# A change to a kernel

A Trainium2 kernel in raw Bass. Each change is traced through the code before it is run; then its result is given, and at the end why.

## The inputs

From the reference program:

~~~python
D_MODEL = 1024
BATCH = 1
SEQ = 1024
DEPTH = 1
ATT_HEADS = 8
ATT_KV_HEADS = 2
ATT_GROUP = ATT_HEADS // ATT_KV_HEADS
ATT_HEAD_DIM = 64
WINDOW = 128
ATT_BLOCK = 128
ROPE_THETA = 500000.0
ROPE_DIM = ATT_HEAD_DIM // 4
DN_HEADS = 4
DN_KEY_DIM = 128
DN_VAL_DIM = 128
DN_CONV = 4
DN_CHUNK = 64
ATT_Q_W = ATT_HEADS * ATT_HEAD_DIM
ATT_KV_W = ATT_KV_HEADS * ATT_HEAD_DIM
DN_QK_W = DN_HEADS * DN_KEY_DIM
DN_V_W = DN_HEADS * DN_VAL_DIM
DN_QKV_W = 2 * DN_QK_W + DN_V_W
MIX_W = ATT_Q_W + DN_V_W
IN_W = ATT_Q_W + 2 * ATT_KV_W + DN_QKV_W + DN_V_W + 2 * DN_HEADS
IN_SPLITS = (ATT_Q_W,
             ATT_Q_W + ATT_KV_W,
             ATT_Q_W + 2 * ATT_KV_W,
             ATT_Q_W + 2 * ATT_KV_W + DN_QKV_W,
             ATT_Q_W + 2 * ATT_KV_W + DN_QKV_W + DN_V_W,
             ATT_Q_W + 2 * ATT_KV_W + DN_QKV_W + DN_V_W + DN_HEADS)
PEER_HEADS = 8
PEER_KEYS = 128
PEER_EXPERTS = PEER_KEYS * PEER_KEYS
PEER_QDIM = 256
PEER_HALF = PEER_QDIM // 2
def setup_inputs(seed: int = 0):
    key = jax.random.key(seed)
    ks = jax.random.split(key, 17)
    f32 = jnp.float32
    def nrm(k, shape, scale):
        return jax.random.normal(k, shape, f32) * scale
    def gain(k, shape):
        return 1.0 + 0.02 * jax.random.normal(k, shape, f32)
    return {
        'x': nrm(ks[0], (BATCH, SEQ, D_MODEL), 1.0),
        'norm1_w': gain(ks[1], (DEPTH, D_MODEL)),
        'w_in': nrm(ks[2], (DEPTH, D_MODEL, IN_W), D_MODEL ** -0.5),
        'att_q_norm': gain(ks[3], (DEPTH, ATT_HEAD_DIM)),
        'att_k_norm': gain(ks[4], (DEPTH, ATT_HEAD_DIM)),
        'att_sinks': nrm(ks[5], (DEPTH, ATT_HEADS), 0.5),
        'dn_conv_w': nrm(ks[6], (DEPTH, DN_CONV, DN_QKV_W), DN_CONV ** -0.5),
        'dn_A_log': jnp.log(jax.random.uniform(ks[7], (DEPTH, DN_HEADS), f32, 1.0, 16.0)),
        'dn_dt_bias': 1.0 + 0.1 * jax.random.normal(ks[8], (DEPTH, DN_HEADS), f32),
        'dn_out_norm': gain(ks[9], (DEPTH, DN_VAL_DIM)),
        'w_out': nrm(ks[10], (DEPTH, MIX_W, D_MODEL), MIX_W ** -0.5),
        'norm2_w': gain(ks[11], (DEPTH, D_MODEL)),
        'peer_w_query': nrm(ks[12], (DEPTH, D_MODEL, PEER_HEADS * PEER_QDIM), D_MODEL ** -0.5),
        'peer_sub_keys1': nrm(ks[13], (DEPTH, PEER_KEYS, PEER_HALF), PEER_HALF ** -0.5),
        'peer_sub_keys2': nrm(ks[14], (DEPTH, PEER_KEYS, PEER_HALF), PEER_HALF ** -0.5),
        'peer_expert_down': nrm(ks[15], (DEPTH, PEER_EXPERTS, D_MODEL), D_MODEL ** -0.5),
        'peer_expert_up': nrm(ks[16], (DEPTH, PEER_EXPERTS, D_MODEL), PEER_HEADS ** -0.5),
    }
def setup_inputs(seed=0):
    import zlib
    import numpy as np
    out = dict(_drawn_inputs(seed))
    spreads = {}
    factors = {'att_q_norm': 6.416,
     'att_k_norm': 6.986,
     'att_sinks': 200.0,
     'dn_dt_bias': 37.891,
     'dn_out_norm': 9.298,
     'dn_A_log': 4.795,
     'norm2_w': 9.699}
    for name, (base, spread) in spreads.items():
        noise = np.random.default_rng([zlib.crc32(name.encode()), seed]).standard_normal(out[name].shape)
        drawn = base * np.exp(spread * noise) if base else spread * noise
        out[name] = jnp.asarray(drawn.astype(out[name].dtype))
    for name, factor in factors.items():
        out[name] = (out[name] * factor).astype(out[name].dtype)
    return out
~~~

## The kernel

This version passes the check below. Parts that the changes do not touch are left out, as marked.

~~~python
from contextlib import ExitStack
import numpy as np
import concourse.bass as bass
from concourse import mybir
F32 = mybir.dt.float32
U32 = mybir.dt.uint32
ALU = mybir.AluOpType
ACT = mybir.ActivationFunctionType
AX = mybir.AxisListType
P = 128
SEQ, D = 1024, 1024
TILES, KT = SEQ // P, D // P
AH, KVH, HD, ROPE = 8, 2, 64, 16
DH, DK, CONV = 4, 128, 4
QK_W = (AH + KVH) * HD
# ... lines 16 to 18 left out
IN_W = BETA0 + 2 * DH
CH = 512
N_IN, N_OUT, N_QRY = -(-IN_W // CH), D // CH, 4
CHUNKS = N_IN + N_OUT + N_QRY
PH, NKEY, TOPK = 8, 128, 16
SLOTS = PH * TOPK
EPS = 1e-6
LEVELS = 7
RING = 8
DOT_LEAD = 8
DIAG_LEAD = 4
HALF = SLOTS // 2
NW = 2
DIAGS = 16
NEG = -1e30
R_QK, R_DT, R_AL, R_SINK, R_DNW, R_N2 = 0, QK_W, QK_W + DH, QK_W + 2 * DH, QK_W + 2 * DH + AH, QK_W + 2 * DH + AH + DK
R_W = R_N2 + D
C_ID, C_ONE, C_TRI, C_LEV = 0, P, 2 * P, 3 * P
C_M0 = C_LEV + LEVELS * P
C_M1 = C_M0 + 2 * P
C_IOTA = C_M1 + 2 * P
C_EPS = C_IOTA + TOPK
# ... lines 41 to 47 stand in the diff
        self.sem, self.n = sem, n
    def upto(self, t, k):
        return t * self.n + k
def chunk_cols(c):
    return min(CH, IN_W - c * CH) if c < N_IN else CH
def build(nc, x_rope, weights, experts_down, experts_up, rows, cols, consts, out):
    with ExitStack() as ctx:
        def sb(name, shape, dt=F32):
            return ctx.enter_context(nc.sbuf_tensor(name, shape, dt))
        def sem(name):
            return ctx.enter_context(nc.semaphore(name))
        def steps(name, n):
            return Steps(sem(name), n)
# ... lines 61 to 67 left out
        hT = sb("hT", [P, KT, P])
        proj = sb("proj", [P, IN_W])
# ... lines 70 to 72 left out
        bufA = sb("bufA", [P, 2048])
        bufB = sb("bufB", [P, 2048])
        st = sb("st", [P, 96])
# ... lines 76 to 80 left out
        mix = sb("mix", [P, D])
        x2 = sb("x2", [P, D])
        h2 = sb("h2", [P, D])
        x2c = sb("x2c", [P, D])
# ... lines 85 to 91 stand in the diff
        gsum = sb("gsum", [P, 2, PH])
        idx = sb("idx", [P, SLOTS], U32)
        idxc = sb("idxc", [P, SLOTS], U32)
        idxu = sb("idxu", [P, SLOTS], U32)
        gatesc = sb("gatesc", [P, SLOTS])
        dots = sb("dots", [P, SLOTS])
        act_s = sb("act_s", [P, SLOTS])
        wgt = sb("wgt", [P, SLOTS])
        diag = sb("diag", [P, DIAGS, P])
        W = ctx.enter_context(nc.psum_tensor("W", [P, 6, 512], F32))
# ... lines 102 to 104 left out
        iota16 = cst[:, C_IOTA:C_IOTA + TOPK]
        eps = cst[:, C_EPS:C_EPS + 1]
        norm1 = col[:, K_N1:K_N1 + KT]
        convw = col[:, K_CONV:K_CONV + CONV * 12].rearrange("p (i b) -> p i b", i=CONV)
        keysT = col[:, K_KEYS:K_KEYS + 2 * NKEY].rearrange("p (s k) -> p s k", s=2)
# ... lines 110 to 120 left out
        qk = yflat[:, 0:QK_W]
        qk2 = yflat[:, QK_W:2 * QK_W].rearrange("p (n d) -> p n d", d=HD)
        rope_c = yflat[:, 2 * QK_W:2 * QK_W + 160].rearrange("p (n s e) -> p n s e", s=2, e=8)
        rope_s = ya[:, 0:2, 0:80].rearrange("p s (n e) -> p n s e", e=8)
        qs_s, ktok, o_sq = yb[:, 0:4, :], yb[:, 4:8, :], yb[:, 8:12, :]
        kd = ktok
        o_dn = ya[:, 0:4, :]
# ... lines 128 to 134 stand in the diff
        out_sb = mix
        def bank(b, n=4):
            return W[:, b, :].rearrange("p (n i) -> p n i", n=n)
        def flat(ap):
            return ap.rearrange("p a b -> p (a b)")
        def over_last(ap, n):
            return ap.unsqueeze(2).broadcast_to([P, ap.shape[1], n])
        def over_mid(ap, n):
            return ap.unsqueeze(1).broadcast_to([P, n, ap.shape[1]])
        consts_in = sem("consts_in")
        x_in = sem("x_in")
        w_in = [sem(f"w_in{i}") for i in range(NW)]
# ... lines 147 to 150 left out
        N1 = steps("norm1_step", 6)
        MM = steps("chunk_mm", CHUNKS)
        MV = steps("window_moved", 1)
        EV = steps("chunk_out", N_IN + N_QRY)
        AT = steps("att_step", 19)
        PT = steps("probs_t", 5)
        DN = steps("dn_step", 16)
        GT = steps("gate_step", 21)
        SG = steps("silu_gate", 1)
        CO = steps("core_step", 18)
        LV = steps("level_step", 4 * LEVELS)
        LM = steps("level_mask", LEVELS)
# ... lines 163 to 169 stand in the diff
        down_free = sem("down_free")
        gelu_done = sem("gelu_done")
        wgt_done = sem("wgt_done")
        diag_done = sem("diag_done")
        up_free = sem("up_free")
        out_ready = sem("out_ready")
        stored = sem("stored")
# ... lines 177 to 179 left out
        def interleaved(eng, segments, slots, lead=0, hand=lambda t: None, final=lambda u, t: None):
            assert len(segments) == len(SEG_SLOTS)
            for seg in segments:
                seg(0)
            hand(0)
            slots(0, 0, lead)
            final(None, 0)
            with eng.Fori(1, TILES) as t:
                k = lead
                for seg, n in zip(segments, SEG_SLOTS):
                    seg(t)
                    slots(t - 1, min(k, SLOTS), min(k + n, SLOTS))
                    k += n
                hand(t)
                slots(t, 0, lead)
                final(t - 1, t)
            slots(TILES - 1, lead, SLOTS)
            final(TILES - 1, None)
        @block.sync
        def _(sp):
# ... lines 200 to 218 stand in the diff
            for reg in (tile_no, late_no, down_no, up_no):
                pool.reg_mov(reg, DIAGS - RING if reg is up_no else 0)
            def wait_next(sem_, reg):
                pool.reg_add(reg, reg, 1)
                pool.wait_ge(consts_in, 48)
                pool.wait_ge(sem_, reg)
# ... lines 225 to 248 left out
        def _(pe):
            pe.wait_ge(consts_in, 48)
            pe.sem_inc(up_free, DIAGS)
            def chunk(t, c, dst, src):
                pe.wait_ge(w_in[c % NW], t * PER_W + 16 * (c // NW + 1))
                n = chunk_cols(c)
                wc = wring[:, c % NW, 0:KT * n].rearrange("p (k n) -> p k n", k=KT)
                for k in range(KT):
                    last = pe.matmul(dst[:, 0:n], src[:, k, :], wc[:, k, :], start=k == 0, stop=k == KT - 1)
                last.then_inc(MM.sem, 1)
            def transposes(dst, blocks):
                for j, b in enumerate(blocks):
                    last = pe.transpose(dst[:, j, :], b, ident)
# ... lines 262 to 280 stand in the diff
                    last = transposes(bank(2 + g), [proj[:, DN0 + P * b:DN0 + P * b + P]
                                                    for b in range(4 * g, 4 * g + 4)])
                last.then_inc(DN.sem, 1)
                pe.wait_ge(AT.sem, AT.upto(t, 8))
                transposes(bank(0), [flat(qk2[:, 2 * j:2 * j + 2, :]) for j in range(4)])
                pe.transpose(W[:, 1, 0:P], flat(qk2[:, AH:AH + KVH, :]), ident).then_inc(AT.sem, 1)
            def scores_seg(t):
                pe.wait_ge(AT.sem, AT.upto(t, 11))
# ... lines 289 to 294 left out
                last.then_inc(AT.sem, 1)
            def pv_seg(t):
                pe.wait_ge(AT.sem, AT.upto(t, 17))
# ... lines 298 to 309 left out
            def qk_norm_seg(t):
# ... lines 311 to 317 left out
            def decay_seg(t):
                pe.wait_ge(PT.sem, PT.upto(t, 5))
                pe.wait_ge(GT.sem, GT.upto(t, 14))
                pe.matmul(W[:, 0, 0:DH], tri, gs[:, 13, :], start=True, stop=True).then_inc(GT.sem, 1)
# ... lines 322 to 324 left out
            def core_a(t):
# ... lines 326 to 340 left out
            def level(m):
                def seg(t):
                    pe.wait_ge(LM.sem, LM.upto(t, m + 1))
                    if m:
                        pe.wait_ge(LV.sem, LV.upto(t, 4 * m))
                    else:
                        pe.wait_ge(CO.sem, CO.upto(t, 4))
                    for hh in range(DH):
                        last = pe.matmul(bank(2)[:, hh, :], lm[:, m % 2, hh, :], inv[:, hh, :], start=True, stop=True)
                    last.then_inc(LV.sem, 1)
                    pe.wait_ge(LV.sem, LV.upto(t, 4 * m + 2))
                    for hh in range(DH):
                        last = pe.matmul(bank(4)[:, hh, :], yy[:, hh, :], invT[:, hh, :], start=True, stop=True)
                    if m < LEVELS - 1:
                        for hh in range(DH):
                            last = pe.matmul(bank(3)[:, hh, :], invT[:, hh, :], yy[:, hh, :], start=True, stop=True)
                    last.then_inc(LV.sem, 1)
                return seg
            def core_b(t):
                pe.wait_ge(LV.sem, LV.upto(t, 4 * LEVELS))
# ... lines 361 to 367 left out
                    last = pe.matmul(bank(4)[:, hh, :], kd[:, hh, :], vn[:, hh, :], start=True, stop=True)
                last.then_inc(CO.sem, 1)
            def mix_seg(t):
# ... lines 371 to 405 stand in the diff
                if k0 == 0:
                    pe.wait_ge(handed_late, u + 1)
                for k in range(k0, k1):
                    pe.wait_ge(diag_done, u * SLOTS + k + 1)
                    pe.wait_ge(up_in[k % RING], u * PER_RING + 16 * (k // RING + 1))
                    for c in range(2):
                        last = pe.matmul(acc[:, c, :], diag[:, k % DIAGS, :],
                                         up_ring[:, k % RING, CH * c:CH * c + CH],
# ... lines 414 to 417 left out
        def _(act):
            act.wait_ge(consts_in, 48)
            act.activation(gs[:, 23, :], row[:, R_AL:R_AL + DH], ACT.Exp).then_inc(negA.sem, 1)
            def norm1_seg(t):
                if not isinstance(t, int):
                    act.wait_ge(idx_ready, t)
                act.wait_ge(x_in, t * 16 + 16)
                act.activation(h, xt[:, 0:D], ACT.Square, accum_out=st[:, 0:1]).then_inc(N1.sem, 1)
                act.wait_ge(N1.sem, N1.upto(t, 1))
                act.activation(st[:, 1:2], st[:, 0:1], ACT.Sqrt, bias=eps, scale=1.0 / D).then_inc(N1.sem, 1)
                act.wait_ge(N1.sem, N1.upto(t, 3))
                act.activation(h, xt[:, 0:D], ACT.Copy, scale=st[:, 2:3]).then_inc(N1.sem, 1)
# ... lines 430 to 446 stand in the diff
                    last = act.copy(cin[:, 4 * g:4 * g + 4, CONV - 1:], bank(2 + g))
                last.then_inc(DN.sem, 1)
                act.wait_ge(AT.sem, AT.upto(t, 9))
                act.copy(qT[:, :, :], bank(0)).then_inc(AT.sem, 1)
            def scores_seg(t):
                act.wait_ge(AT.sem, AT.upto(t, 16))
                for hh in range(AH):
                    act.activation(bufA[:, 256 * hh:256 * hh + 256], bufA[:, 256 * hh:256 * hh + 256], ACT.Exp,
                                   bias=st[:, 40 + hh:41 + hh], accum_out=st[:, 56 + hh:57 + hh])
                act.activation(st[:, 64:72], st[:, 48:56], ACT.Exp).then_inc(AT.sem, 1)
            def pv_seg(t):
# ... lines 458 to 461 left out
            def qk_norm_seg(t):
# ... lines 463 to 465 left out
                act.activation(yb[:, 0:8, :], ya[:, 0:8, :], ACT.Square).then_inc(DN.sem, 1)
                act.wait_ge(DN.sem, DN.upto(t, 12))
                act.activation(yb[:, 0:8, :], W[:, 2:4, :].rearrange("p b (n i) -> p (b n) i", n=4), ACT.Sqrt,
                               bias=eps).then_inc(DN.sem, 1)
# ... lines 470 to 472 left out
                act.copy(vtok, bank(5)).then_inc(SG.sem, 1)
            def decay_seg(t):
                act.wait_ge(GT.sem, GT.upto(t, 3))
                act.activation(gs[:, 3, :], gs[:, 2, :], ACT.Exp)
                act.activation(gs[:, 4, :], proj[:, BETA0:BETA0 + DH], ACT.Exp, scale=-1.0).then_inc(GT.sem, 1)
# ... lines 478 to 481 left out
                act.activation(gs[:, 17:20, :], gs[:, 14:17, :], ACT.Exp).then_inc(GT.sem, 1)
            def none(t):
                pass
            def level(m):
                def seg(t):
                    act.wait_ge(LV.sem, LV.upto(t, 4 * m + 1))
                    act.copy(yy[:, :, :], bank(2)).then_inc(LV.sem, 1)
                return seg
            def core_b(t):
                act.wait_ge(CO.sem, CO.upto(t, 7))
                act.copy(vn[:, :, :], bank(2)).then_inc(CO.sem, 1)
                act.wait_ge(CO.sem, CO.upto(t, 11))
                act.activation(o_sq, o_dn, ACT.Square).then_inc(CO.sem, 1)
                act.wait_ge(CO.sem, CO.upto(t, 13))
                act.activation(gs[:, 21, :], gs[:, 20, :], ACT.Sqrt, bias=eps, scale=1.0 / DK).then_inc(CO.sem, 1)
            def mix_seg(t):
                act.wait_ge(OU.sem, OU.upto(t, 1))
                for g in range(2):
                    last = act.copy(hT[:, 4 * g:4 * g + 4, :], bank(g))
                last.then_inc(OU.sem, 1)
            def norm2_seg(t):
                act.wait_ge(OU.sem, OU.upto(t, 3))
                act.activation(h, x2[:, :], ACT.Square, accum_out=st[:, 80:81]).then_inc(OU.sem, 1)
                act.wait_ge(OU.sem, OU.upto(t, 4))
                act.activation(st[:, 81:82], st[:, 80:81], ACT.Sqrt, bias=eps, scale=1.0 / D).then_inc(OU.sem, 1)
                act.wait_ge(OU.sem, OU.upto(t, 8))
# ... lines 508 to 526 stand in the diff
                    act.activation(act_s[:, k:k + 2], dots[:, k:k + 2], ACT.Gelu).then_inc(gelu_done, 1)
                    act.wait_ge(gelu_done, u * (SLOTS // 2) + k // 2 + 1)
                    for j in (k, k + 1):
                        act.activation(wgt[:, j:j + 1], act_s[:, j:j + 1], ACT.Copy,
                                       scale=gatesc[:, j:j + 1]).then_inc(wgt_done, 1)
                    act.wait_ge(wgt_done, u * SLOTS + k + 2)
                    for j in (k, k + 1):
# ... lines 534 to 547 stand in the diff
            def wait_before_max(stage, t, k):
                if isinstance(t, int):
                    dve.wait_ge(stage.sem, stage.upto(t, k))
                    return
                dve.reg_mul(level_reg, t, stage.n)
                dve.reg_add(level_reg, level_reg, k)
                dve.wait_ge(consts_in, 48)
                dve.wait_ge(stage.sem, level_reg)
# ... lines 556 to 559 left out
            dve.wait_ge(consts_in, 48)
            dve.wait_ge(negA.sem, 1)
            dve.tensor_scalar(gs[:, 22, :], gs[:, 23, :], -1.0, None, ALU.mult).then_inc(negA.sem, 1)
            dve.wait_ge(negA.sem, 2)
            dve.wait_ge(cleared, 4)
            def norm1_seg(t):
                dve.wait_ge(N1.sem, N1.upto(t, 2))
                dve.reciprocal(st[:, 2:3], st[:, 1:2]).then_inc(N1.sem, 1)
                dve.wait_ge(N1.sem, N1.upto(t, 5))
# ... lines 569 to 571 left out
                last.then_inc(N1.sem, 1)
            def none(t):
                pass
            def qk_seg(t):
                dve.wait_ge(AT.sem, AT.upto(t, 1))
                dve.tensor_reduce(st[:, 10:20], h[:, 0:QK_W].rearrange("p (n d) -> p n d", d=HD), AX.X,
                                  ALU.add).then_inc(AT.sem, 1)
                dve.wait_ge(AT.sem, AT.upto(t, 3))
                dve.reciprocal(st[:, 30:40], st[:, 20:30]).then_inc(AT.sem, 1)
                dve.wait_ge(AT.sem, AT.upto(t, 4))
                qk3 = qk.rearrange("p (n d) -> p n d", d=HD)
                dve.tensor_tensor(qk3, proj[:, 0:QK_W].rearrange("p (n d) -> p n d", d=HD),
                                  over_last(st[:, 30:40], HD), ALU.mult).then_inc(AT.sem, 1)
                dve.wait_ge(AT.sem, AT.upto(t, 5))
# ... lines 586 to 612 left out
            def softmax_seg(t):
# ... lines 614 to 632 left out
            def conv_seg(t):
# ... lines 634 to 652 left out
            def qk_norm_seg(t):
# ... lines 654 to 659 left out
            def decay_seg(t):
# ... lines 661 to 706 left out
            def core_a(t):
# ... lines 708 to 714 left out
                dve.tensor_tensor(lt, lt, bank(1), ALU.mult).then_inc(CO.sem, 1)
# ... lines 716 to 722 left out
                dve.tensor_tensor(rr, vb, ks_s, ALU.subtract).then_inc(CO.sem, 1)
                dve.tensor_tensor(kd, ktok, over_last(gs[:, 17, :], P), ALU.mult)
            def level(m):
                def seg(t):
                    if m < LEVELS - 1:
                        masked(t, m + 1).then_inc(LM.sem, 1)
                    dve.wait_ge(LV.sem, LV.upto(t, 4 * m + 3))
                    if m < LEVELS - 1:
                        dve.tensor_tensor(inv, inv, bank(3), ALU.subtract)
                    dve.tensor_tensor(invT, invT, bank(4), ALU.subtract).then_inc(LV.sem, 1)
                return seg
            def core_b(t):
                dve.wait_ge(CO.sem, CO.upto(t, 9))
                dve.tensor_tensor(o_dn, qs_s, bank(3), ALU.add)
                dve.tensor_tensor(state[:, :, :], state[:, :, :], over_last(gs[:, 18, :], P),
                                  ALU.mult).then_inc(CO.sem, 1)
                dve.wait_ge(CO.sem, CO.upto(t, 10))
                dve.tensor_tensor(state[:, :, :], state[:, :, :], bank(4), ALU.add).then_inc(CO.sem, 1)
                dve.wait_ge(CO.sem, CO.upto(t, 12))
                dve.tensor_reduce(gs[:, 20, :], o_sq, AX.X, ALU.add).then_inc(CO.sem, 1)
                dve.wait_ge(CO.sem, CO.upto(t, 14))
                dve.reciprocal(gs[:, 20, :], gs[:, 21, :]).then_inc(CO.sem, 1)
                dve.wait_ge(CO.sem, CO.upto(t, 15))
                dve.tensor_tensor(o_dn, o_dn, over_last(gs[:, 20, :], P), ALU.mult).then_inc(CO.sem, 1)
                dve.wait_ge(CO.sem, CO.upto(t, 16))
                dve.tensor_tensor(o_dn, o_dn, over_mid(dn_w, DH), ALU.mult).then_inc(CO.sem, 1)
                dve.wait_ge(CO.sem, CO.upto(t, 17))
                dve.tensor_tensor(mix[:, 512:D], flat(o_dn), proj[:, GATE0:BETA0], ALU.mult).then_inc(CO.sem, 1)
            def out_seg(t):
                dve.wait_ge(MM.sem, MM.upto(t, N_IN + N_OUT))
                dve.tensor_tensor(x2[:, :], xt[:, 0:D], flat(W[:, 2:4, :]), ALU.add).then_inc(OU.sem, 1)
            def norm2_seg(t):
                dve.wait_ge(OU.sem, OU.upto(t, 5))
                dve.reciprocal(st[:, 82:83], st[:, 81:82]).then_inc(OU.sem, 1)
                dve.wait_ge(OU.sem, OU.upto(t, 6))
# ... lines 758 to 846 stand in the diff
                    down = down_ring[:, k % RING, :]
                    dve.tensor_tensor_reduce(out=down, in0=down, in1=h2c[:, :], scale=1.0, scalar=0.0,
                                             op0=ALU.mult, op1=ALU.add, accum_out=dots[:, k:k + 1]).then_inc(down_free, 1)
            def hand(t):
                if not isinstance(t, int):
                    dve.wait_ge(down_free, t * SLOTS + RING)
                    dve.wait_ge(wgt_done, t * SLOTS)
                dve.wait_ge(idx_ready, t + 1)
                dve.tensor_copy(idxc[:, :], idx[:, :])
                dve.tensor_copy(idxu[:, 0:HALF], idx[:, 0:HALF])
                dve.tensor_copy(gatesc[:, :], flat(gates[:, :, :]))
                dve.tensor_copy(h2c[:, :], h2[:, :]).then_inc(handed, 1)
                dve.wait_ge(handed, t + 1)
            def final(u, t):
                if u is not None:
                    dve.wait_ge(up_free, u * SLOTS + DIAGS + SLOTS)
                    dve.tensor_tensor(out_sb[:, :], x2c[:, :], flat(acc[:, :, :]), ALU.add).then_inc(out_ready, 1)
                    dve.wait_ge(out_ready, u + 1)
                if t is not None:
                    dve.tensor_copy(idxu[:, HALF:SLOTS], idx[:, HALF:SLOTS])
                    dve.tensor_copy(x2c[:, :], x2[:, :]).then_inc(handed_late, 1)
            dve.sem_inc(down_free, RING)
            interleaved(dve, segments, slots, DOT_LEAD, hand, final)
def kernel(x, norm1_w, w_in, att_q_norm, att_k_norm, att_sinks, dn_conv_w, dn_A_log, dn_dt_bias, dn_out_norm,
# ... lines 871 to 884 left out
    def chunks(w):
        out_ = np.zeros((-(-w.shape[1] // CH), P, KT * CH), np.float32)
        for c in range(out_.shape[0]):
            part = w[:, c * CH:(c + 1) * CH]
# ... lines 889 to 911 left out
~~~

## The check

Each version is built for the chip and then run in the instruction-level simulator with its race detector on. The run must end, and the outputs must be finite and agree with the reference within bounds. A version can fail by a data race, a semaphore race, a deadlock, NaN or inf, wrong values, a read of memory that it has not written, or a refusal by the build. The simulator fills memory that was never written with NaN and refuses most reads of bytes that still belong to an earlier tile. The race detector takes semaphore waits and drains, with what follows from them, as order. Queue order serves between TensorE's matmuls and transposes, except in the row-tile case below; on another engine it does not order a compute instruction's write after an earlier compute instruction's read, whatever the distance. It also counts as data races, when nothing orders them, two engines on one PSUM bank and 32-partition quadrant, reads included; two matmuls from different row tiles of one tiling mode into one bank and quadrant; and two Pool instructions in which different Q7 cores both read or both write the same 16 partitions, the cores being counted from each operand's start partition. A wait on an engine's compute instruction covers its earlier compute instructions. Most reads of SBUF or PSUM bytes last written under another tensor's name are refused, padding included.

## Change 1, to the kernel above

~~~diff
--- before.py
+++ after.py
@@ -41,7 +41,8 @@
 C_W = C_EPS + 1
 K_N1, K_CONV, K_KEYS = 0, KT, KT + CONV * 12
 K_W = K_KEYS + 2 * NKEY
-SEG_SLOTS = [4, 6, 6, 4, 6, 4, 4, 4, 4] + [4] * LEVELS + [4, 4, 6, 2, 8, 6, 4, 4, 4, 4, 12]
+SEG_SLOTS = ([4, 2] + [4] * N_IN + [4, 6, 4, 4, 6, 4] + [2] * LEVELS + [4, 4, 2, 4, 4]
+             + [4] * N_QRY + [4, 8, 8, 2])
 assert sum(SEG_SLOTS) == SLOTS and all(n % 2 == 0 for n in SEG_SLOTS)
 class Steps:
     def __init__(self, sem, n):
@@ -85,7 +86,7 @@
         h2c = sb("h2c", [P, D])
         v16 = sb("v16", [P, 2 * PH, TOPK])
         i16 = sb("i16", [P, 2 * PH, TOPK], U32)
-        top = sb("top", [P, PH, TOPK])
+        top_s = sb("top_s", [P, PH, TOPK])
         sel = sb("sel", [P, PH, TOPK], U32)
         sab = sb("sab", [P, 2, SLOTS], U32)
         gates = sb("gates", [P, PH, TOPK])
@@ -128,7 +129,6 @@
         dec = proj[:, 0:512].rearrange("p (h i) -> p h i", h=DH)
         lm = proj[:, DN0:DN0 + 1024].rearrange("p (n h i) -> p n h i", n=2, h=DH)
         intra = proj[:, DN0 + 1024:DN0 + 1536].rearrange("p (h i) -> p h i", h=DH)
-        sc2 = proj[:, 0:2048].rearrange("p (n k) -> p n k", k=NKEY)
         sabf = mix[:, 0:256].rearrange("p (s m) -> p s m", s=2)
         pick = mix[:, 256:512].rearrange("p (s m) -> p s m", s=2)
         i16f = mix[:, 512:768].rearrange("p (n k) -> p n k", k=TOPK)
@@ -163,7 +163,8 @@
         OU = steps("out_step", 9)
         QT = steps("query_t", 2 * N_QRY)
         SC = steps("key_scores", N_QRY)
-        TK = steps("topk_step", 20)
+        TK = steps("topk_step", 15 * N_QRY)
+        SM = steps("gate_softmax", 4)
         idx_ready = sem("idx_ready")
         handed = sem("handed")
         handed_late = sem("handed_late")
@@ -200,19 +201,45 @@
             sp.dma_start(cst[:, :], consts).then_inc(consts_in, 16)
             sp.dma_start(row[:, :], rows.broadcast_to([P, R_W])).then_inc(consts_in, 16)
             sp.dma_start(col[:, :], cols).then_inc(consts_in, 16)
-            def loads(t):
+            counted = sp.alloc_register("counted")
+            def wait_apart(sem_, t, n, k):
+                if isinstance(t, int):
+                    sp.wait_ge(sem_, t * n + k)
+                    return
+                sp.reg_mul(counted, t, n)
+                sp.reg_add(counted, counted, k)
+                sp.wait_ge(consts_in, 48)
+                sp.wait_ge(sem_, counted)
+            def load_x(t):
                 tok = slice(0, P) if isinstance(t, int) else bass.ds(t * P, P)
-                if not isinstance(t, int):
-                    sp.wait_ge(OU.sem, OU.upto(t - 1, 3))
                 sp.dma_start(xt[:, :], x_rope[tok, :]).then_inc(x_in, 16)
-                for c in range(CHUNKS):
-                    if not (isinstance(t, int) and c < NW):
+            def load_chunks(t, chunks, first=False):
+                for c in chunks:
+                    if not first:
                         sp.wait_ge(MM.sem, MM.upto(t, c - NW + 1))
                     n = chunk_cols(c)
                     sp.dma_start(wring[:, c % NW, 0:KT * n], weights[c, :, 0:KT * n]).then_inc(w_in[c % NW], 16)
-            loads(0)
-            with sp.Fori(1, TILES) as t:
-                loads(t)
+            def next_tile(t):
+                wait_apart(OU.sem, t, OU.n, 3)
+                load_x(t + 1)
+                load_chunks(t + 1, range(NW))
+            def store_before(t):
+                u = t - 1
+                tok = slice(u * P, u * P + P) if isinstance(u, int) else bass.ds(u * P, P)
+                wait_apart(out_ready, t, 1, 0)
+                sp.dma_start(out[tok, :], out_sb[:, :]).then_inc(stored, 16)
+                wait_apart(stored, t, 16, 0)
+            load_x(0)
+            load_chunks(0, range(NW), first=True)
+            load_chunks(0, range(NW, CHUNKS))
+            next_tile(0)
+            with sp.Fori(1, TILES - 1) as t:
+                load_chunks(t, range(NW, CHUNKS))
+                next_tile(t)
+                store_before(t)
+            load_chunks(TILES - 1, range(NW, CHUNKS))
+            store_before(TILES - 1)
+            store_before(TILES)
         @block.gpsimd
         def _(pool):
             tile_no, late_no, down_no, up_no = (pool.alloc_register(n) for n in ("tile_no", "late_no", "down_no", "up_no"))
@@ -262,19 +289,18 @@
                 return last
             def norm1_seg(t):
                 if not isinstance(t, int):
-                    pe.wait_ge(TK.sem, TK.upto(t - 1, 4))
+                    pe.wait_ge(idx_ready, t)
                 pe.wait_ge(N1.sem, N1.upto(t, 4))
                 transposes(bank(0), [h[:, P * j:P * j + P] for j in range(4)])
                 transposes(bank(1), [h[:, P * j:P * j + P] for j in range(4, 8)]).then_inc(N1.sem, 1)
-            def proj_a(t):
-                pe.wait_ge(N1.sem, N1.upto(t, 6))
-                for c in range(3):
-                    chunk(t, c, W[:, 2 + c, :], hT)
-            def proj_b(t):
-                for c in range(3, N_IN):
+            def project(c):
+                def seg(t):
+                    if c == 0:
+                        pe.wait_ge(N1.sem, N1.upto(t, 6))
                     if c >= 4:
                         pe.wait_ge(EV.sem, EV.upto(t, c - 3))
                     chunk(t, c, W[:, 2 + c % 4, :], hT)
+                return seg
             def transpose_seg(t):
                 pe.wait_ge(EV.sem, EV.upto(t, N_IN))
                 for g in range(3):
@@ -371,35 +397,40 @@
                 pe.wait_ge(CO.sem, CO.upto(t, 18))
                 transposes(bank(0), [mix[:, P * j:P * j + P] for j in range(4)])
                 transposes(bank(1), [mix[:, P * j:P * j + P] for j in range(4, 8)]).then_inc(OU.sem, 1)
-            def out_seg(t):
-                pe.wait_ge(OU.sem, OU.upto(t, 2))
-                for c in range(2):
+            def project_out(c):
+                def seg(t):
+                    pe.wait_ge(OU.sem, OU.upto(t, 2))
                     chunk(t, N_IN + c, W[:, 2 + c, :], hT)
+                return seg
             def norm2_seg(t):
                 pe.wait_ge(OU.sem, OU.upto(t, 7))
                 transposes(bank(0), [h2[:, P * j:P * j + P] for j in range(4)])
                 transposes(bank(1), [h2[:, P * j:P * j + P] for j in range(4, 8)]).then_inc(OU.sem, 1)
-            def query_mm(t):
-                pe.wait_ge(OU.sem, OU.upto(t, 9))
-                for c in range(N_QRY):
-                    chunk(t, N_IN + N_OUT + c, W[:, 2 + c, :], hT)
-            def key_seg(t):
-                for c in range(N_QRY):
-                    pe.wait_ge(EV.sem, EV.upto(t, N_IN + c + 1))
-                    if c >= 2:
-                        pe.wait_ge(QT.sem, QT.upto(t, 2 * c - 2))
-                    transposes(bank(c % 2), [bufA[:, CH * c + P * j:CH * c + P * j + P]
-                                             for j in range(4)]).then_inc(QT.sem, 1)
-                    pe.wait_ge(QT.sem, QT.upto(t, 2 * c + 2))
-                    for j in range(4):
-                        last = pe.matmul(W[:, 2 + c, P * j:P * j + P], bufB[:, CH * c + P * j:CH * c + P * j + P],
-                                         keysT[:, j % 2, :], start=True, stop=True)
-                    last.then_inc(SC.sem, 1)
+            def query(c):
+                def seg(t):
+                    if c < N_QRY:
+                        pe.wait_ge(OU.sem, OU.upto(t, 9))
+                        chunk(t, N_IN + N_OUT + c, W[:, 2 + c, :], hT)
+                    if c > 0:
+                        keys(t, c - 1)
+                return seg
+            def keys(t, c):
+                pe.wait_ge(EV.sem, EV.upto(t, N_IN + c + 1))
+                if c >= 2:
+                    pe.wait_ge(QT.sem, QT.upto(t, 2 * c - 2))
+                transposes(bank(c % 2), [bufA[:, CH * c + P * j:CH * c + P * j + P]
+                                         for j in range(4)]).then_inc(QT.sem, 1)
+                pe.wait_ge(QT.sem, QT.upto(t, 2 * c + 2))
+                for j in range(4):
+                    last = pe.matmul(W[:, 2 + c, P * j:P * j + P], bufB[:, CH * c + P * j:CH * c + P * j + P],
+                                     keysT[:, j % 2, :], start=True, stop=True)
+                last.then_inc(SC.sem, 1)
             def none(t):
                 pass
-            segments = [norm1_seg, proj_a, proj_b, transpose_seg, scores_seg, pv_seg, qk_norm_seg, decay_seg,
-                        core_a] + [level(m) for m in range(LEVELS)] + [
-                        core_b, mix_seg, out_seg, norm2_seg, query_mm, key_seg, none, none, none, none, none]
+            segments = [none, norm1_seg] + [project(c) for c in range(N_IN)] + [
+                transpose_seg, scores_seg, pv_seg, qk_norm_seg, decay_seg, core_a] + [
+                level(m) for m in range(LEVELS)] + [core_b, mix_seg, project_out(0), project_out(1), norm2_seg] + [
+                query(c) for c in range(N_QRY + 1)] + [none, none, none]
             def slots(u, k0, k1):
                 if k0 == k1:
                     return
@@ -430,17 +461,18 @@
             def copy_chunk(t, c, dst, src):
                 act.wait_ge(MM.sem, MM.upto(t, c + 1))
                 act.copy(dst, src).then_inc(EV.sem, 1)
-            def proj_a(t):
-                for c in range(2):
-                    copy_chunk(t, c, proj[:, CH * c:CH * c + CH], W[:, 2 + c, :])
-            def proj_b(t):
-                act.wait_ge(EV.sem, EV.upto(t, 2))
-                act.activation(h[:, 0:QK_W], proj[:, 0:QK_W], ACT.Square).then_inc(AT.sem, 1)
-                act.wait_ge(AT.sem, AT.upto(t, 2))
-                act.activation(st[:, 20:30], st[:, 10:20], ACT.Sqrt, bias=eps, scale=1.0 / HD).then_inc(AT.sem, 1)
-                for c in range(2, N_IN):
+            def project(c):
+                def seg(t):
+                    if c == 2:
+                        act.wait_ge(EV.sem, EV.upto(t, 2))
+                        act.activation(h[:, 0:QK_W], proj[:, 0:QK_W], ACT.Square).then_inc(AT.sem, 1)
+                    if c == 3:
+                        act.wait_ge(AT.sem, AT.upto(t, 2))
+                        act.activation(st[:, 20:30], st[:, 10:20], ACT.Sqrt, bias=eps,
+                                       scale=1.0 / HD).then_inc(AT.sem, 1)
                     n = chunk_cols(c)
                     copy_chunk(t, c, proj[:, CH * c:CH * c + n], W[:, 2 + c % 4, 0:n])
+                return seg
             def transpose_seg(t):
                 act.wait_ge(DN.sem, DN.upto(t, 2))
                 for g in range(3):
@@ -508,19 +540,21 @@
                 for g in range(2):
                     last = act.copy(hT[:, 4 * g:4 * g + 4, :], bank(g))
                 last.then_inc(OU.sem, 1)
-            def query_out(t):
-                for c in range(N_QRY):
-                    copy_chunk(t, N_IN + N_OUT + c, bufA[:, CH * c:CH * c + CH], W[:, 2 + c, :])
-            def key_seg(t):
-                for c in range(N_QRY):
-                    act.wait_ge(QT.sem, QT.upto(t, 2 * c + 1))
-                    act.copy(bufB[:, CH * c:CH * c + CH], W[:, c % 2, :]).then_inc(QT.sem, 1)
+            def query(c):
+                def seg(t):
+                    if c < N_QRY:
+                        copy_chunk(t, N_IN + N_OUT + c, bufA[:, CH * c:CH * c + CH], W[:, 2 + c, :])
+                    if c > 0:
+                        act.wait_ge(QT.sem, QT.upto(t, 2 * c - 1))
+                        act.copy(bufB[:, CH * c - CH:CH * c], W[:, (c - 1) % 2, :]).then_inc(QT.sem, 1)
+                return seg
             def gate_exp(t):
-                act.wait_ge(TK.sem, TK.upto(t, 10))
-                act.activation(gates[:, :, :], gates[:, :, :], ACT.Exp).then_inc(TK.sem, 1)
-            segments = [norm1_seg, proj_a, proj_b, transpose_seg, scores_seg, pv_seg, qk_norm_seg, decay_seg,
-                        none] + [level(m) for m in range(LEVELS)] + [
-                        core_b, mix_seg, none, norm2_seg, query_out, key_seg, none, none, gate_exp, none, none]
+                act.wait_ge(SM.sem, SM.upto(t, 1))
+                act.activation(gates[:, :, :], gates[:, :, :], ACT.Exp).then_inc(SM.sem, 1)
+            segments = [none, norm1_seg] + [project(c) for c in range(N_IN)] + [
+                transpose_seg, scores_seg, pv_seg, qk_norm_seg, decay_seg, none] + [
+                level(m) for m in range(LEVELS)] + [core_b, mix_seg, none, none, norm2_seg] + [
+                query(c) for c in range(N_QRY + 1)] + [none, gate_exp, none]
             def slots(u, k0, k1):
                 for k in range(k0, k1, 2):
                     act.wait_ge(down_free, u * SLOTS + RING + k + 2)
@@ -534,14 +568,7 @@
                         act.wait_ge(up_free, u * SLOTS + j + 1)
                         act.activation(diag[:, j % DIAGS, :], ident, ACT.Copy,
                                        scale=wgt[:, j:j + 1]).then_inc(diag_done, 1)
-            def finish(u, t):
-                if u is None:
-                    return
-                tok = slice(u * P, u * P + P) if isinstance(u, int) else bass.ds(u * P, P)
-                act.wait_ge(out_ready, u + 1)
-                act.dma_start(out[tok, :], out_sb[:, :]).then_inc(stored, 16)
-                act.wait_ge(stored, u * 16 + 16)
-            interleaved(act, segments, slots, DIAG_LEAD, final=finish)
+            interleaved(act, segments, slots, DIAG_LEAD)
         @block.vector
         def _(dve):
             level_reg = dve.alloc_register("level_reg")
@@ -758,89 +785,100 @@
                 dve.scalar_tensor_tensor(out=h2[:, :], in0=x2[:, :], scalar=st[:, 82:83], in1=norm2,
                                          op0=ALU.mult, op1=ALU.mult).then_inc(OU.sem, 1)
             s_in = flat(W[:, 2:6, :]).rearrange("p (n k) -> p n k", k=NKEY)
-            def top_a(t):
-                for n in range(2 * PH):
-                    if n % 4 == 0:
-                        wait_before_max(SC, t, n // 4 + 1)
-                    last = dve.max(v16[:, n, 0:8], s_in[:, n, :])
-                last.then_inc(TK.sem, 1)
-                wait_before_max(TK, t, 1)
-                for n in range(2 * PH):
-                    last = dve.match_replace(sc2[:, n, :], v16[:, n, 0:8], s_in[:, n, :], -3e38)
-                last.then_inc(TK.sem, 1)
-            def top_b(t):
-                wait_before_max(TK, t, 2)
-                for n in range(2 * PH):
-                    last = dve.max(v16[:, n, 8:16], sc2[:, n, :])
-                last.then_inc(TK.sem, 1)
-                for n in range(2 * PH):
-                    last = dve.max_index(i16[:, n, 0:8], v16[:, n, 0:8], s_in[:, n, :])
-                last.then_inc(TK.sem, 1)
-                wait_before_max(TK, t, 3)
-                for n in range(2 * PH):
-                    last = dve.max_index(i16[:, n, 8:16], v16[:, n, 8:16], sc2[:, n, :])
-                last.then_inc(TK.sem, 1)
-            cand = bufA[:, :].rearrange("p (n a b) -> p n a b", a=TOPK, b=TOPK)
-            cand2 = bufA[:, :].rearrange("p (n c) -> p n c", n=PH)
-            left = proj[:, 0:2048].rearrange("p (n c) -> p n c", n=PH)
-            v_h = v16[:, :, :].rearrange("p (n s) k -> p n s k", s=2)
-            def top_c(t):
-                dve.wait_ge(TK.sem, TK.upto(t, 5))
-                for n in range(PH):
-                    last = dve.tensor_tensor(cand[:, n], over_last(v_h[:, n, 0, :], TOPK),
-                                             over_mid(v_h[:, n, 1, :], TOPK), ALU.add)
-                last.then_inc(TK.sem, 1)
-                wait_before_max(TK, t, 6)
-                for n in range(PH):
-                    last = dve.max(top[:, n, 0:8], cand2[:, n, :])
-                last.then_inc(TK.sem, 1)
-                wait_before_max(TK, t, 7)
-                for n in range(PH):
-                    last = dve.match_replace(left[:, n, :], top[:, n, 0:8], cand2[:, n, :], -3e38)
-                last.then_inc(TK.sem, 1)
-            def top_d(t):
-                wait_before_max(TK, t, 8)
-                for n in range(PH):
-                    last = dve.max(top[:, n, 8:16], left[:, n, :])
-                last.then_inc(TK.sem, 1)
-                dve.wait_ge(TK.sem, TK.upto(t, 9))
-                dve.tensor_tensor(gates[:, :, :], top[:, :, :], over_last(top[:, :, 0], TOPK),
-                                  ALU.subtract).then_inc(TK.sem, 1)
-                for n in range(PH):
-                    dve.max_index(sel[:, n, 0:8], top[:, n, 0:8], cand2[:, n, :])
-                for n in range(PH):
-                    dve.max_index(sel[:, n, 8:16], top[:, n, 8:16], left[:, n, :])
-                dve.wait_ge(TK.sem, TK.upto(t, 11))
-                dve.tensor_reduce(gsum[:, 0, :], gates[:, :, :], AX.X, ALU.add).then_inc(TK.sem, 1)
-                dve.wait_ge(TK.sem, TK.upto(t, 12))
-                dve.reciprocal(gsum[:, 1, :], gsum[:, 0, :])
-                dve.tensor_scalar(sab[:, 0, :], flat(sel[:, :, :]), 4, None, ALU.logical_shift_right)
-                dve.tensor_scalar(sab[:, 1, :], flat(sel[:, :, :]), TOPK - 1, None, ALU.bitwise_and).then_inc(TK.sem, 1)
-            def top_e(t):
-                dve.wait_ge(TK.sem, TK.upto(t, 13))
-                dve.tensor_tensor(gates[:, :, :], gates[:, :, :], over_last(gsum[:, 1, :], TOPK), ALU.mult)
-                dve.tensor_copy(sabf[:, :, :], sab[:, :, :])
-                dve.tensor_copy(i16f[:, :, :], i16[:, :, :]).then_inc(TK.sem, 1)
-                i_h = i16f[:, :, :].rearrange("p (n s) k -> p n s k", s=2)
-                own = bufB[:, :].rearrange("p (m k) -> p m k", k=TOPK)
-                for s in range(2):
-                    dve.wait_ge(TK.sem, TK.upto(t, 14 + 3 * s))
-                    dve.tensor_tensor(own, over_last(sabf[:, s, :], TOPK), over_mid(iota16, SLOTS),
-                                      ALU.is_equal).then_inc(TK.sem, 1)
-                    dve.wait_ge(TK.sem, TK.upto(t, 15 + 3 * s))
-                    for n in range(PH):
-                        last = dve.tensor_tensor(own[:, TOPK * n:TOPK * n + TOPK, :], own[:, TOPK * n:TOPK * n + TOPK, :],
-                                                 over_mid(i_h[:, n, s, :], TOPK), ALU.mult)
-                    last.then_inc(TK.sem, 1)
-                    dve.wait_ge(TK.sem, TK.upto(t, 16 + 3 * s))
-                    last = dve.tensor_reduce(pick[:, s, :], own, AX.X, ALU.add)
-                    last.then_inc(TK.sem, 1)
-                dve.wait_ge(TK.sem, TK.upto(t, 20))
-                dve.scalar_tensor_tensor(out=idx[:, :], in0=pick[:, 0, :], scalar=float(NKEY), in1=pick[:, 1, :],
-                                         op0=ALU.mult, op1=ALU.add).then_inc(idx_ready, 1)
-            segments = [norm1_seg, none, qk_seg, transpose_seg, softmax_seg, conv_seg, qk_norm_seg, decay_seg,
-                        core_a] + [level(m) for m in range(LEVELS)] + [
-                        core_b, none, out_seg, norm2_seg, none, none, top_a, top_b, lambda t: (top_c(t), top_d(t)), top_e, none]
+            def top(c):
+                items, heads = range(4 * c, 4 * c + 4), range(2 * c, 2 * c + 2)
+                sc2 = proj[:, 0:512].rearrange("p (n k) -> p n k", n=4)
+                left = proj[:, 512:1024].rearrange("p (n k) -> p n k", n=2)
+                own = proj[:, 1024:2048].rearrange("p (s m k) -> p s m k", s=2, k=TOPK)
+                cand = bufA[:, CH * c:CH * c + CH].rearrange("p (n a b) -> p n a b", a=TOPK, b=TOPK)
+                sums = bufA[:, CH * c:CH * c + CH].rearrange("p (n k) -> p n k", n=2)
+                mine = slice(2 * TOPK * c, 2 * TOPK * c + 2 * TOPK)
+                v_h = v16[:, 4 * c:4 * c + 4, :].rearrange("p (n s) k -> p n s k", s=2)
+                i_h = i16f[:, 4 * c:4 * c + 4, :].rearrange("p (n s) k -> p n s k", s=2)
+                def seg(t):
+                    def after(k):
+                        wait_before_max(TK, t, 15 * c + k)
+                    wait_before_max(SC, t, c + 1)
+                    for n in items:
+                        last = dve.max(v16[:, n, 0:8], s_in[:, n, :])
+                    last.then_inc(TK.sem, 1)
+                    after(1)
+                    for j, n in enumerate(items):
+                        last = dve.match_replace(sc2[:, j, :], v16[:, n, 0:8], s_in[:, n, :], -3e38)
+                    last.then_inc(TK.sem, 1)
+                    after(2)
+                    for j, n in enumerate(items):
+                        last = dve.max(v16[:, n, 8:16], sc2[:, j, :])
+                    last.then_inc(TK.sem, 1)
+                    for n in items:
+                        dve.max_index(i16[:, n, 0:8], v16[:, n, 0:8], s_in[:, n, :])
+                    after(3)
+                    for j, n in enumerate(items):
+                        last = dve.max_index(i16[:, n, 8:16], v16[:, n, 8:16], sc2[:, j, :])
+                    last.then_inc(TK.sem, 1)
+                    for j in range(2):
+                        last = dve.tensor_tensor(cand[:, j], over_last(v_h[:, j, 0, :], TOPK),
+                                                 over_mid(v_h[:, j, 1, :], TOPK), ALU.add)
+                    last.then_inc(TK.sem, 1)
+                    after(5)
+                    for j, n in enumerate(heads):
+                        last = dve.max(top_s[:, n, 0:8], sums[:, j, :])
+                    last.then_inc(TK.sem, 1)
+                    after(6)
+                    for j, n in enumerate(heads):
+                        last = dve.match_replace(left[:, j, :], top_s[:, n, 0:8], sums[:, j, :], -3e38)
+                    last.then_inc(TK.sem, 1)
+                    after(7)
+                    for j, n in enumerate(heads):
+                        last = dve.max(top_s[:, n, 8:16], left[:, j, :])
+                    last.then_inc(TK.sem, 1)
+                    for j, n in enumerate(heads):
+                        dve.max_index(sel[:, n, 0:8], top_s[:, n, 0:8], sums[:, j, :])
+                    after(8)
+                    for j, n in enumerate(heads):
+                        last = dve.max_index(sel[:, n, 8:16], top_s[:, n, 8:16], left[:, j, :])
+                    last.then_inc(TK.sem, 1)
+                    dve.wait_ge(TK.sem, TK.upto(t, 15 * c + 9))
+                    dve.tensor_scalar(sab[:, 0, mine], flat(sel[:, 2 * c:2 * c + 2, :]), 4, None,
+                                      ALU.logical_shift_right)
+                    dve.tensor_scalar(sab[:, 1, mine], flat(sel[:, 2 * c:2 * c + 2, :]), TOPK - 1, None,
+                                      ALU.bitwise_and).then_inc(TK.sem, 1)
+                    dve.wait_ge(TK.sem, TK.upto(t, 15 * c + 10))
+                    dve.tensor_copy(sabf[:, :, mine], sab[:, :, mine])
+                    dve.tensor_copy(i16f[:, 4 * c:4 * c + 4, :], i16[:, 4 * c:4 * c + 4, :]).then_inc(TK.sem, 1)
+                    dve.wait_ge(TK.sem, TK.upto(t, 15 * c + 11))
+                    for s_ in range(2):
+                        last = dve.tensor_tensor(own[:, s_], over_last(sabf[:, s_, mine], TOPK),
+                                                 over_mid(iota16, 2 * TOPK), ALU.is_equal)
+                    last.then_inc(TK.sem, 1)
+                    dve.wait_ge(TK.sem, TK.upto(t, 15 * c + 12))
+                    for s_ in range(2):
+                        for j in range(2):
+                            part = own[:, s_, TOPK * j:TOPK * j + TOPK, :]
+                            last = dve.tensor_tensor(part, part, over_mid(i_h[:, j, s_, :], TOPK), ALU.mult)
+                    last.then_inc(TK.sem, 1)
+                    dve.wait_ge(TK.sem, TK.upto(t, 15 * c + 13))
+                    for s_ in range(2):
+                        last = dve.tensor_reduce(pick[:, s_, mine], own[:, s_], AX.X, ALU.add)
+                    last.then_inc(TK.sem, 1)
+                    dve.wait_ge(TK.sem, TK.upto(t, 15 * c + 14))
+                    dve.scalar_tensor_tensor(out=idx[:, mine], in0=pick[:, 0, mine], scalar=float(NKEY),
+                                             in1=pick[:, 1, mine], op0=ALU.mult, op1=ALU.add).then_inc(TK.sem, 1)
+                return seg
+            def gate_seg(t):
+                dve.tensor_tensor(gates[:, :, :], top_s[:, :, :], over_last(top_s[:, :, 0], TOPK),
+                                  ALU.subtract).then_inc(SM.sem, 1)
+                dve.wait_ge(SM.sem, SM.upto(t, 2))
+                dve.tensor_reduce(gsum[:, 0, :], gates[:, :, :], AX.X, ALU.add).then_inc(SM.sem, 1)
+                dve.wait_ge(SM.sem, SM.upto(t, 3))
+                dve.reciprocal(gsum[:, 1, :], gsum[:, 0, :]).then_inc(SM.sem, 1)
+                dve.wait_ge(SM.sem, SM.upto(t, 4))
+                dve.tensor_tensor(gates[:, :, :], gates[:, :, :], over_last(gsum[:, 1, :], TOPK),
+                                  ALU.mult).then_inc(idx_ready, 1)
+            segments = [none, norm1_seg, none, none, none, qk_seg, none, none,
+                        transpose_seg, softmax_seg, conv_seg, qk_norm_seg, decay_seg, core_a] + [
+                level(m) for m in range(LEVELS)] + [core_b, none, none, out_seg, norm2_seg] + [
+                none, none] + [top(c) for c in range(N_QRY)] + [gate_seg, none]
             def slots(u, k0, k1):
                 for k in range(k0, k1):
                     dve.wait_ge(down_in[k % RING], u * PER_RING + 16 * (k // RING + 1))
~~~

### Trace

**Step 1. Inventory.**
- `SEG_SLOTS` is rewritten.
- `top` becomes `top_s`, [P, 8, 16].
- The wide `sc2` view of `proj` is dropped.
- `TK` becomes 60 steps per tile, and `SM` is added with 4.
- SP: `loads` splits into `load_x`, `load_chunks`, `next_tile` and `store_before`. SP takes over the output store, with register waits in `wait_apart`.
- PE: `norm1_seg` waits on `idx_ready`. Projection, output and query become one chunk per segment, and `keys(c-1)` is merged into `query(c)`.
- ACT: segments split likewise, `gate_exp` uses `SM`, and `finish` (store and `stored` wait) is removed.
- DVE: `top_a`..`top_e` become `top(c)` plus `gate_seg`. `own` moves from `bufB` to `proj[:, 1024:2048]`.

**Step 2. Segment counts.** IN_W = 512 + 256 + 1536 + 512 + 8 = 2824, so N_IN = 6 and CHUNKS = 12. The slot sum is 6 + 24 + 28 + 14 + 18 + 16 + 22 = 128 = SLOTS, every entry is even, and there are 34 entries. PE: 2+6+6+7+5+5+3 = 34. ACT is the same. DVE: 8+6+7+5+2+4+2 = 34. Both asserts hold.

**Step 3. Do the segments stall each other?** DVE `qk_seg` is index 5, the index of `project(3)`. ACT issues Square (AT 1) at index 4 and waits AT 2 at index 5, which DVE raises from AT 1 alone. `query(c)` on ACT copies chunk c, then takes the transpose of c-1; PE runs in the same order. Slot leads remain 8 for DVE, 4 for ACT, 0 for PE, and each engine runs its segment i before group i. No cycle appears.

**Step 4. PE banks in the query stage.** Chunk c writes bank 2+c; `keys(t, c)` writes bank 2+c again after `QT` 2c+2, an ACT increment that follows its `EV` copy out of that bank. Transposes use bank c%2: c = 2 waits QT 2, c = 3 waits QT 4, the ACT copies of banks 0 and 1. DVE reads bank 2+c only after SC c+1, while PE has moved to other banks. The reuse of banks 0 and 1 is closed by `pe.wait_ge(QT.sem, QT.upto(t, 2 * c - 2))`. At the tile edge, `pe.wait_ge(idx_ready, t)` covers all DVE score reads.

**Step 5. `top(c)` counting.** Increments: max 1, replace 2, max 3, index 4, sums 5, max 6, replace 7, max 8, index 9, sab 10, copies 11, equal 12, multiply 13, reduce 14, idx 15. Total 60 = `15 * N_QRY`. Each reader waits for its producer: sums read after 5, `left` after 7, `sel` after 9, `own` after 12, 13 and 14. For c = 1, `after(1)` is TK 16, which covers chunk 0's readers of `sc2`, `left` and `own`.

**Step 6. Reused bytes.** `sc2` takes proj 0..511, `left` 512..1023, `own` 2·32·16 = 1024 columns from 1024, all inside the former 0..2047. Older PE readers of the decay and level data precede SC. `cand` overwrites bufA chunk c; PE's transposes of it precede SC c+1. In the top-k stage DVE no longer touches `bufB`, so ACT may still fill it. `top_s` is fully written before `gate_seg`; its last write was waited at `15*3+8`.

**Step 7. Gate softmax.** SM 1 is DVE's subtraction, 2 ACT's exp, 3 the sum, 4 the reciprocal, each awaited before use. The final multiply raises `idx_ready`, and a wait on it covers the earlier idx writes.

**Step 8. SP order and weight counts.** Tile 0: chunks 0, 1 unguarded; chunk 2 waits MM 1, chunk 11 waits MM 10. `next_tile(0)` waits OU 3, then tile 1's chunks wait MM 11 and 12. `Fori(1, 7)` runs t = 1..6, each storing u = t-1 after out_ready >= t. DVE's `final(t-1, t)` needs only chunks of tile t, already loaded, so no deadlock.

**Step 9. Which rows does `load_x` read?** `tok = slice(0, P) if isinstance(t, int) else bass.ds(t * P, P)`. `next_tile(0)` calls `load_x(t + 1)` with Python int 1. The test is true, so rows 0..127 are loaded again for tile 1 instead of rows 128..255. `x_in` still reaches 32, so nothing stalls. Tile 1's residual x, rope rows and projections are tile 0's, and the delta state is polluted afterwards. Values are finite but wrong in rows 128..255. That is a certain value fault.

**Step 10. Who protects `out_sb` after `finish` was removed?** `out_sb = mix`. The removed lines were `act.wait_ge(out_ready, u + 1)`, the DMA, and `act.wait_ge(stored, u * 16 + 16)`. ACT's later diagonals followed that wait, and through `diag_done` and `up_free` so did DVE's next `final`.
Middle trip, t = 3: DVE writes `out_sb` for u = 2; SP stores it, waits stored >= 48, then returns to `load_chunks(4, 2..)`. PE cannot finish chunk 2 of tile 4 without `w_in`, and tile 4's writers of `mix` follow the whole projection through MM and EV. That case is ordered.

**Step 11. Last trip.** t = 7: `final(6, 7)` writes `out_sb` and raises out_ready to 7. SP runs `store_before(7)`: the DMA reads `out_sb`, then SP alone waits stored >= 112. No weight load follows. DVE goes on to `slots(7, 8, 128)` and `final(7, None)`, whose only wait before the add is `dve.wait_ge(up_free, u * SLOTS + DIAGS + SLOTS)` = 896 + 16 + 128 = 1040. `up_free` comes from PE, which waits on `handed_late`, `diag_done` and `up_in`; ACT's diagonals wait on `down_free`, `gelu_done`, `wgt_done` and `up_free`. No printed wait on these engines depends on stored 112. So `dve.tensor_tensor(out_sb[:, :], x2c[:, :], flat(acc[:, :, :]), ALU.add)` for u = 7 is unordered with the DMA read for u = 6. The Trainium skill (DMA: Bandwidth & Descriptors) makes the full completion increment the evidence that a transfer has ended, and DVE never depends on it here. Part of the Pool body is left out; its printed registers count tiles, downs and ups, with none for stores.

**Step 12. Weighing.** Two faults stand. The unordered write over the tile 6 store exists on every schedule, since no semaphore chain joins them, and the race detector would meet it during the run. The wrong x rows for tile 1 are certain too, but show only when outputs are compared after the run. The forecast is a data race on `mix`/`out_sb` between the SP store and DVE's last `final`, with wrong values as the next possibility.

Verdict before the run: it fails with a data race (chance of passing: 3 in 100).

### Result

The version failed with a data race.

~~~text
RaceCondition: Single-core race (core 0)
WRITE(mix) without proper synchronization with prior op READ(mix) that updates stored to 112, but this WRITE only waited on stored >= 96. The prior op is SDMA packets on HWDGE queue of SP (qSPDynamicHW) engines 0,1,2,3,4,5,6,7,8,9,10,11,12,13,14,15 (#113 on engine 0).
Prior Instruction I-192 :  SP DMACopy wait:S[out_ready]>=7 out=[dt.float32@out_set+786432:[[1024, 128], [1, 1024]]] in=[dt.float32@mix_set:[[1024, 128], [1, 1024]]] queue=qSPDynamicHW mode=Copy oob_is_err=True cce_op=AluOpType.bypass single_packet=False ant_dge_precooked=True  update:S[stored]+=16
Current Instruction I-9342 : DVE TensorTensor wait:S[up_free]>=1040 out=[dt.float32@mix_set:[[1024, 128], [1, 1024]]] in=[dt.float32@x2c_set:[[1024, 128], [1, 1024]], dt.float32@acc_set:[[1024, 128], [1, 1024]]] op=AluOpType.add  update:S[out_ready]++1
~~~

## Trying a fix

Step 11 found it: DVE's last `final` writes `mix` after `up_free` >= 1040, knowing only `stored` >= 96, while SP's seventh store reads `mix` until 112. DVE needs that wait; earlier trips are ordered through weights. Step 9's wrong row slice needs mending too.

~~~diff
--- before.py
+++ after.py
@@ -212,5 +212,5 @@
                 sp.wait_ge(sem_, counted)
             def load_x(t):
-                tok = slice(0, P) if isinstance(t, int) else bass.ds(t * P, P)
+                tok = slice(t * P, t * P + P) if isinstance(t, int) else bass.ds(t * P, P)
                 sp.dma_start(xt[:, :], x_rope[tok, :]).then_inc(x_in, 16)
             def load_chunks(t, chunks, first=False):
@@ -899,4 +899,6 @@
                 if u is not None:
                     dve.wait_ge(up_free, u * SLOTS + DIAGS + SLOTS)
+                    if t is None:
+                        dve.wait_ge(stored, u * 16)
                     dve.tensor_tensor(out_sb[:, :], x2c[:, :], flat(acc[:, :, :]), ALU.add).then_inc(out_ready, 1)
                     dve.wait_ge(out_ready, u + 1)
~~~

`final(7, None)` now waits for `stored` >= 112, the full count of the store that reads `mix`. SP issues that store from `out_ready` 7, already raised, so no cycle arises; the increments to 128 follow the new write. Tile 1 now loads rows 128 to 255. The remaining risk is a value or semaphore fault in the reordered top-k or softmax that the race hid, though their counts agree, so a pass is likely. Chance of passing: 85 in 100.

The patched version passed the check.

The run confirms that the patched version passes the check; it was not run on a chip. The wait cures the race: the last add now follows the full count of the store that reads `mix`. What it gives up is the overlap of that store with the add, which was the fault. The slice edit mends step 9's rows, but no run tested either edit alone, so neither is proven separately.

## Why change 1 failed

The rule is the message's: DVE's write must be ordered, by its own wait or through other waits, after the completion of the DMA that still reads the buffer; here that is the full increment, `stored` 112, which by the Trainium skill (DMA: Bandwidth & Descriptors) shows that the transfer has ended. Before the change, ACT's own wait for the store stood ahead of its remaining diagonals. On a chip the overlap is not excluded, though about 120 slots of work lie between, so damage is unlikely; not run.

The trace in hindsight. The forecast was right. Steps 10 and 11 decided it, and both hold: the middle trip's order and the missing weight load after the last store agree with the message. One detail of step 5 is wrong, without effect on the forecast: `own` is read after 12 and 13 only, while the wait for 14 guards the read of `pick`. The result settles the doubt about the left-out Pool body: it gave DVE no order after that store. Step 3's lead of 0 for PE rests on left-out lines, since PE's call is not printed. Step 9's second fault, rows 0..127 loaded again by `load_x(1)`, follows from the code, but the failing run reports nothing on it. The patched version does not have it: its slice is `slice(t * P, t * P + P)`.

To carry over. When an output store and its completion wait move to another engine, list what that engine issues after the wait in the middle and last trips; if the last trip issues nothing that the buffer's next writer depends on, that writer needs another order after the store, such as its own wait for it.
